# A change to a kernel

A Trainium2 kernel in Tile for eight cores. Each change is traced through the code before it is run; then its result is given, and at the end why.

## The reference

~~~python
import jax, jax.numpy as jnp
from jax import lax
import numpy as np
D_MODEL = 1024
BATCH = 1
SEQ = 1024
DEPTH = 1
MIX_WIDTH = D_MODEL
ATTN_WIDTH = MIX_WIDTH // 2
RET_WIDTH = MIX_WIDTH - ATTN_WIDTH
HEAD_DIM = 64
N_Q_HEADS = ATTN_WIDTH // HEAD_DIM
N_KV_HEADS = 2
GQA_GROUP = N_Q_HEADS // N_KV_HEADS
WINDOW = 128
BLOCK = 128
RET_HEADS = 4
RET_DK = RET_WIDTH // RET_HEADS
RET_DV = RET_WIDTH // RET_HEADS
CHUNK = 128
D_FF = 4 * D_MODEL
EPS = 1e-6
NEG_INF = -1e30
IN_SPLITS = (ATTN_WIDTH, N_KV_HEADS * HEAD_DIM, N_KV_HEADS * HEAD_DIM, RET_HEADS * RET_DK, RET_HEADS * RET_DK, RET_HEADS * RET_DV, RET_WIDTH)
IN_WIDTH = ATTN_WIDTH + 2 * N_KV_HEADS * HEAD_DIM + 2 * RET_HEADS * RET_DK + RET_HEADS * RET_DV + RET_WIDTH
kernel_name = 'hybrid_swa_sink_retention_adaln_block'
def rms_norm(x, gain):
    xf = x.astype(jnp.float32)
    y = xf * lax.rsqrt(jnp.mean(xf * xf, axis=-1, keepdims=True) + EPS)
    return (y * gain.astype(jnp.float32)).astype(x.dtype)
def alibi_slopes(n):
    return jnp.exp2(-8.0 * jnp.arange(1, n + 1, dtype=jnp.float32) / n)
def with_previous_block(t):
    prev = jnp.concatenate([jnp.zeros_like(t[:, :1]), t[:, :-1]], axis=1)
    return jnp.concatenate([prev, t], axis=2)
def sliding_window_sink_attention(q, k, v, q_gain, k_gain, sinks):
    b, s = q.shape[0], q.shape[1]
    nb = s // BLOCK
    q = rms_norm(q, q_gain).reshape(b, nb, BLOCK, N_KV_HEADS, GQA_GROUP, HEAD_DIM)
    k = with_previous_block(rms_norm(k, k_gain).reshape(b, nb, BLOCK, N_KV_HEADS, HEAD_DIM))
    v = with_previous_block(v.reshape(b, nb, BLOCK, N_KV_HEADS, HEAD_DIM))
    scores = jnp.einsum('bnqkgd,bnskd->bnkgqs', q, k, preferred_element_type=jnp.float32) * (HEAD_DIM ** -0.5)
    q_pos = jnp.arange(BLOCK)[:, None]
    k_pos = jnp.arange(2 * BLOCK)[None, :]
    dist = q_pos + BLOCK - k_pos
    valid = (dist >= 0) & (dist < WINDOW)
    valid = valid[None] & ((jnp.arange(nb)[:, None, None] > 0) | (k_pos[None] >= BLOCK))
    bias = -alibi_slopes(N_Q_HEADS)[:, None, None] * dist.astype(jnp.float32)
    scores = scores + bias.reshape(N_KV_HEADS, GQA_GROUP, BLOCK, 2 * BLOCK)
    scores = jnp.where(valid[None, :, None, None], scores, NEG_INF)
    sink = jnp.broadcast_to(sinks.astype(jnp.float32).reshape(N_KV_HEADS, GQA_GROUP, 1, 1), scores.shape[:-1] + (1,))
    probs = jax.nn.softmax(jnp.concatenate([scores, sink], axis=-1), axis=-1)[..., :-1]
    out = jnp.einsum('bnkgqs,bnskd->bnqkgd', probs.astype(v.dtype), v)
    return out.reshape(b, s, ATTN_WIDTH)
def multiscale_retention(q, k, v, g, norm_gain):
    b, s = q.shape[0], q.shape[1]
    nc = s // CHUNK
    f32 = jnp.float32
    qc = q.astype(f32).reshape(b, nc, CHUNK, RET_HEADS, RET_DK)
    kc = k.astype(f32).reshape(b, nc, CHUNK, RET_HEADS, RET_DK) * (RET_DK ** -0.5)
    vc = v.astype(f32).reshape(b, nc, CHUNK, RET_HEADS, RET_DV)
    log_gamma = jnp.log1p(-jnp.exp2(-5.0 - jnp.arange(RET_HEADS, dtype=f32)))
    idx = jnp.arange(CHUNK, dtype=f32)
    rel = idx[:, None] - idx[None, :]
    decay_in = jnp.where(rel >= 0, jnp.exp(log_gamma[:, None, None] * jnp.maximum(rel, 0.0)), 0.0)
    q_decay = jnp.exp(log_gamma[None, :] * (idx[:, None] + 1.0))
    k_decay = jnp.exp(log_gamma[None, :] * (CHUNK - 1.0 - idx[:, None]))
    chunk_decay = jnp.exp(log_gamma * CHUNK)
    inner = jnp.einsum('bnihd,bnjhd->bnhij', qc, kc) * decay_in
    o_inner = jnp.einsum('bnhij,bnjhe->bnihe', inner, vc)
    kv = jnp.einsum('bnjhd,bnjhe->bnhde', kc * k_decay[:, :, None], vc)
    def step(state, kv_n):
        return chunk_decay[None, :, None, None] * state + kv_n, state
    _, prev = lax.scan(step, jnp.zeros((b, RET_HEADS, RET_DK, RET_DV), f32), jnp.moveaxis(kv, 1, 0))
    prev = jnp.moveaxis(prev, 0, 1)
    o_cross = jnp.einsum('bnihd,bnhde->bnihe', qc, prev) * q_decay[:, :, None]
    o = (o_inner + o_cross).reshape(b, s, RET_HEADS, RET_DV)
    mu = jnp.mean(o, axis=-1, keepdims=True)
    var = jnp.mean(jnp.square(o - mu), axis=-1, keepdims=True)
    o = ((o - mu) * lax.rsqrt(var + EPS)).reshape(b, s, RET_WIDTH) * norm_gain.astype(f32)
    return (jax.nn.silu(g.astype(f32)) * o).astype(q.dtype)
def hybrid_layer(x, c_act, norm1_g, norm2_g, w_ada, b_ada, w_in, q_norm_g, k_norm_g, sinks, ret_norm_g, w_out, w_mlp1, w_mlp2):
    b, s = x.shape[0], x.shape[1]
    ada = (c_act @ w_ada + b_ada)[:, None, :]
    shift1, scale1, gate1, shift2, scale2, gate2 = jnp.split(ada, 6, axis=-1)
    h = rms_norm(x, norm1_g) * (1.0 + scale1) + shift1
    proj = h @ w_in
    offsets = np.cumsum(IN_SPLITS)[:-1].tolist()
    aq, ak, av, rq, rk, rv, rg = jnp.split(proj, offsets, axis=-1)
    attn = sliding_window_sink_attention(
        aq.reshape(b, s, N_Q_HEADS, HEAD_DIM),
        ak.reshape(b, s, N_KV_HEADS, HEAD_DIM),
        av.reshape(b, s, N_KV_HEADS, HEAD_DIM),
        q_norm_g, k_norm_g, sinks)
    ret = multiscale_retention(
        rq.reshape(b, s, RET_HEADS, RET_DK),
        rk.reshape(b, s, RET_HEADS, RET_DK),
        rv.reshape(b, s, RET_HEADS, RET_DV),
        rg, ret_norm_g)
    mixed = jnp.concatenate([attn.astype(x.dtype), ret.astype(x.dtype)], axis=-1) @ w_out
    x = x + gate1 * mixed
    h = rms_norm(x, norm2_g) * (1.0 + scale2) + shift2
    x = x + gate2 * (jnp.square(jax.nn.relu(h @ w_mlp1)) @ w_mlp2)
    return x
def setup_float32(seed: int = 0) -> dict:
    key = jax.random.key(0)
    ks = jax.random.split(key, 14)
    f32 = jnp.float32
    def normal(k, shape, scale):
        return jax.random.normal(k, shape, f32) * scale
    return {
        'x': normal(ks[0], (BATCH, SEQ, D_MODEL), 1.0),
        'c': normal(ks[1], (BATCH, D_MODEL), 1.0),
        'norm1_g': 1.0 + normal(ks[2], (DEPTH, D_MODEL), 0.05),
        'norm2_g': 1.0 + normal(ks[3], (DEPTH, D_MODEL), 0.05),
        'w_ada': normal(ks[4], (DEPTH, D_MODEL, 6 * D_MODEL), 0.5 * D_MODEL ** -0.5),
        'b_ada': normal(ks[5], (DEPTH, 6 * D_MODEL), 0.02),
        'w_in': normal(ks[6], (DEPTH, D_MODEL, IN_WIDTH), D_MODEL ** -0.5),
        'q_norm_g': 1.0 + normal(ks[7], (DEPTH, HEAD_DIM), 0.05),
        'k_norm_g': 1.0 + normal(ks[8], (DEPTH, HEAD_DIM), 0.05),
        'sinks': normal(ks[9], (DEPTH, N_Q_HEADS), 0.5),
        'ret_norm_g': 1.0 + normal(ks[10], (DEPTH, RET_WIDTH), 0.05),
        'w_out': normal(ks[11], (DEPTH, MIX_WIDTH, D_MODEL), MIX_WIDTH ** -0.5),
        'w_mlp1': normal(ks[12], (DEPTH, D_MODEL, D_FF), D_MODEL ** -0.5),
        'w_mlp2': normal(ks[13], (DEPTH, D_FF, D_MODEL), D_FF ** -0.5),
    }
def reference_float32(x, c, norm1_g, norm2_g, w_ada, b_ada, w_in, q_norm_g, k_norm_g, sinks, ret_norm_g, w_out, w_mlp1, w_mlp2):
    c_act = jax.nn.silu(c)
    for layer in range(DEPTH):
        x = hybrid_layer(x, c_act, norm1_g[layer], norm2_g[layer], w_ada[layer], b_ada[layer], w_in[layer],
                         q_norm_g[layer], k_norm_g[layer], sinks[layer], ret_norm_g[layer], w_out[layer],
                         w_mlp1[layer], w_mlp2[layer])
    return x
_drawn_inputs = setup_float32
def setup_float32(seed=0):
    import zlib
    import numpy as np
    out = dict(_drawn_inputs(seed))
    spreads = {}
    factors = {'norm1_g': 3.787,
     'q_norm_g': 8.0,
     'k_norm_g': 8.0,
     'sinks': 200.0,
     'ret_norm_g': 7.364,
     'norm2_g': 8.0}
    for name, (base, spread) in spreads.items():
        noise = np.random.default_rng([zlib.crc32(name.encode()), seed]).standard_normal(out[name].shape)
        drawn = base * np.exp(spread * noise) if base else spread * noise
        out[name] = __import__('jax').numpy.asarray(drawn.astype(out[name].dtype))
    for name, factor in factors.items():
        out[name] = (out[name] * factor).astype(out[name].dtype)
    return out
def setup_inputs():
    return {k: jnp.asarray(v).astype(jnp.bfloat16) for k, v in setup_float32(0).items()}
def reference(**inputs):
    out = reference_float32(**{k: v.astype(jnp.float32) for k, v in inputs.items()})
    return jax.tree.map(lambda v: v.astype(jnp.bfloat16), out)
~~~

## The kernel

This version passes the check below.

~~~python
import numpy as np
import ml_dtypes
from concourse import bass, mybir
from concourse.libnrt import (
    PhysicalAddress,
    get_dma_mask_from_physical,
    logical_to_physical_core_id,
)
from concourse.kernels.custom_comms.operand import DstId, remote_transfer
BF = mybir.dt.bfloat16
F32 = mybir.dt.float32
ACT = mybir.ActivationFunctionType
OP = mybir.AluOpType
AX = mybir.AxisListType
P = 128
D = 1024
EPS = 1e-6
def input_shard_spec():
    pair = ("core_a", "core_b")
    every = ("core_a", "core_b", "hbm")
    return {
        "x": (None, pair, None),
        "c": (None, every),
        "w_ada": (None, every, None),
        "w_mlp1": (None, None, "hbm"),
        "w_mlp2": (None, "hbm", None),
    }
def _tables():
    q = np.arange(P)[:, None]
    k = np.arange(2 * P)[None, :]
    dist = q + P - k
    dist_t = np.where((dist >= 0) & (dist < P), dist, 1e35).astype(np.float32)
    j = np.arange(P)[:, None]
    i = np.arange(P)[None, :]
    tri = (i >= j).astype(np.float32)
    first = np.full((P, P), 1e35, np.float32)
    cb = np.zeros((8, P, 6 * P), np.float32)
    for r in range(8):
        cb[r] = np.concatenate([first if r < 2 else dist_t[:, :P], dist_t, tri, np.ones((P, P), np.float32), tri], axis=1)
    cb = cb.astype(ml_dtypes.bfloat16)
    eye = np.eye(P, dtype=np.float32).astype(ml_dtypes.bfloat16)
    cf = np.zeros((8, P, 16), np.float64)
    pos = np.arange(P)
    for r in range(8):
        pair, c = divmod(r, 2)
        for b in range(2):
            n = 2 * pair + b
            for h in range(2):
                lg = np.log1p(-np.exp2(-5.0 - (2 * c + h)))
                cf[r, :, b * 2 + h] = P ** -0.5 * np.exp(-lg * (P * n + pos + 1))
                cf[r, :, 4 + b * 2 + h] = np.exp(lg * (P * n + pos + 1))
        for hh in range(4):
            cf[r, :, 8 + hh] = -np.exp2(-(4.0 * c + hh + 1))
    return eye, cb, cf.astype(np.float32)
def _route(src_logical, dst_logical, node):
    ps = logical_to_physical_core_id(src_logical, node, trn_type="TRN2")
    pd = logical_to_physical_core_id(dst_logical, node, trn_type="TRN2")
    return ps, pd, get_dma_mask_from_physical(ps, pd)
def _arm_count():
    table = [
        sorted(_route(b + r, b + d, node) for b in range(0, 128, 8) for r in range(8) for d in range(8))
        for node in (0, 1)
    ]
    by_phys = [
        {logical_to_physical_core_id(lg, node, trn_type="TRN2"): lg % 8 for lg in range(128)}
        for node in (0, 1)
    ]
    return 128 if table[0] == table[1] and by_phys[0] == by_phys[1] else 512
def kernel(tc, ins, outs):
    nc = tc.nc
    out = outs[0]
    n_arms = _arm_count()
    eye_np, cb_np, cf_np = _tables()
    eye_d = nc.inline_tensor(eye_np, name="k_eye")
    cb_d = nc.inline_tensor(cb_np, name="k_cb")
    cf_d = nc.inline_tensor(cf_np, name="k_cf")
    def send(cc, plan, engines=(mybir.EngineType.Pool,), extra=None):
        for arm in tc.SwitchCoreId(list(engines), n=n_arms):
            r = arm.logical % 8
            base = arm.logical - r
            taken, transfers = 0, []
            routes = []
            for dst_rank, n_eng, src, dst, sem in plan(r):
                pd = logical_to_physical_core_id(base + dst_rank, arm.node_id_4 & 1, trn_type="TRN2")
                routes.append((get_dma_mask_from_physical(arm.pa.phys, pd), pd, n_eng, src, dst, sem))
            routes.sort(key=lambda route: bin(route[0]).count("1"))
            for reach, pd, n_eng, src, dst, sem in routes:
                free = reach & ~taken
                mine = [e for e in range(16) if free >> e & 1][:n_eng]
                assert len(mine) == n_eng
                mask = sum(1 << e for e in mine)
                taken |= mask
                pa = PhysicalAddress.from_phys(pd)
                transfers.append(
                    remote_transfer(
                        dst_ids=[DstId(rid=pa.rid, pnc=pa.pnc)],
                        dma_engine_mask=mask,
                        remote_sem=sem.sem,
                        src=src,
                        dst=dst,
                    )
                )
            cc.remote_dma_fused(transfers)
            if extra is not None:
                extra(r)
    with (
        tc.sbuf_pool(name="one", bufs=1) as one,
        tc.sbuf_pool(name="two", bufs=2) as two,
        tc.psum_pool(name="pmm", bufs=3) as pmm,
        tc.psum_pool(name="psc", bufs=2) as psc,
        tc.psum_pool(name="ptp", bufs=2) as ptp,
        tc.psum_pool(name="poo", bufs=1) as poo,
    ):
        def sb(name, shape, dt=BF):
            return one.tile(list(shape), dt, name=name)
        def ps_mm():
            return pmm.tile([P, 512], F32, name="mm")
        def ps_sc():
            return psc.tile([P, 512], F32, name="sc")
        def ps_tp():
            return ptp.tile([P, 8, P], BF, name="tp")
        def ps_oo():
            return poo.tile([P, 512], F32, name="oo")
        ada1_r = sb("ada1_r", [P, 8, 16], F32)
        ada2_r = sb("ada2_r", [P, 8, 32], F32)
        halo = sb("halo", [P, 192])
        u_r = sb("u_r", [P, 4, 256])
        pp_r = [sb(f"pp_r{i}", [P, 512]) for i in range(2)]
        h2_peer = sb("h2_peer", [P, 8, P])
        pb_r = [sb(f"pb_r{i}", [P, 512]) for i in range(2)]
        pieces = [(0, 512), (512, 256), (768, 256)]
        y_r = [sb(f"y_r{i}", [P, 8, n]) for i, (_, n) in enumerate(pieces)]
        shared = [ada1_r, ada2_r, halo, u_r, *pp_r, h2_peer, *pb_r, *y_r]
        nc.scalar.preload_act_table_set("natural_log_exp_and_others")
        c_sb = sb("c_sb", [P, 1])
        nc.scalar.dma_start(out=c_sb[:], in_=ins["c"].rearrange("o p -> p o"))
        ap1 = sb("ap1", [P, 2048])
        nc.sync.dma_start(out=ap1[:], in_=ins["w_ada"][0, :, 0:2048])
        v1 = sb("v1", [56, P])
        nc.scalar.dma_start(out=v1[0:48, :], in_=ins["b_ada"].rearrange("o (r p) -> (o r) p", p=P))
        nc.scalar.dma_start(out=v1[48:56, :], in_=ins["norm1_g"].rearrange("o (r p) -> (o r) p", p=P))
        x_sb = sb("x_sb", [P, 2, D])
        for b in range(2):
            nc.sync.dma_start(out=x_sb[:, b, :], in_=ins["x"][0, b * P : (b + 1) * P, :])
        eye = sb("eye", [P, P])
        nc.scalar.dma_start(out=eye[:], in_=eye_d[:, :])
        core_s = nc.sync.partition_id() % 2
        core_v = nc.vector.partition_id() % 2
        pid_a = nc.scalar.partition_id()
        core_a = pid_a % 2
        win = sb("wslot", [P, 11264])
        wa = win[:, 0:3072].rearrange("p (t c) -> p t c", t=8)
        wk = win[:, 3072:7168].rearrange("p (t c) -> p t c", t=8)
        wq = win[:, 7168:9216].rearrange("p (t c) -> p t c", t=8)
        wg = win[:, 9216:11264].rearrange("p (t c) -> p t c", t=8)
        w_in = ins["w_in"][0].rearrange("(t p) c -> p t c", p=P)
        for t in range(0, 8, 4):
            for lo, col in ((256, 512), (320, 640)):
                nc.sync.dma_start(
                    out=wa[:, t : t + 4, lo : lo + 64], in_=w_in[:, t : t + 4, bass.ds(core_s * 64 + col, 64)]
                )
            for u in (t, t + 2):
                nc.sync.dma_start(out=wa[:, u : u + 2, 0:256], in_=w_in[:, u : u + 2, bass.ds(core_s * 256, 256)])
        v2 = sb("v2", [12, P])
        nc.scalar.dma_start(out=v2[8:9, 0:64], in_=ins["q_norm_g"][:, :])
        nc.scalar.dma_start(out=v2[9:10, 0:64], in_=ins["k_norm_g"][:, :])
        nc.scalar.dma_start(out=v2[8:9, 64:128], in_=ins["q_norm_g"][:, :])
        nc.scalar.dma_start(out=v2[9:10, 64:128], in_=ins["k_norm_g"][:, :])
        nc.scalar.dma_start(
            out=v2[10:12, :], in_=ins["ret_norm_g"][:, bass.ds(core_a * 256, 256)].rearrange("o (r p) -> (o r) p", p=P)
        )
        nc.scalar.dma_start(out=v2[0:8, :], in_=ins["norm2_g"].rearrange("o (r p) -> (o r) p", p=P))
        cf = sb("cf", [P, 16], F32)
        nc.scalar.dma_start(out=cf[:], in_=cf_d[bass.ds(pid_a, 1), :, :].rearrange("o p k -> (o p) k"))
        cb = sb("cb", [P, 768])
        nc.scalar.dma_start(out=cb[:], in_=cb_d[bass.ds(pid_a, 1), :, :].rearrange("o p k -> (o p) k"))
        snk = sb("snk", [P, 4])
        nc.scalar.dma_start(out=snk[:], in_=ins["sinks"][:, bass.ds(core_a * 4, 4)].broadcast_to([P, 4]))
        for t in range(0, 8, 2):
            nc.sync.dma_start(out=wk[:, t : t + 2, 0:256], in_=w_in[:, t : t + 2, bass.ds(core_s * 256 + 1280, 256)])
            nc.sync.dma_start(out=wk[:, t : t + 2, 256:512], in_=w_in[:, t : t + 2, bass.ds(core_s * 256 + 1792, 256)])
        for t in range(0, 8, 2):
            nc.sync.dma_start(out=wq[:, t : t + 2, :], in_=w_in[:, t : t + 2, bass.ds(core_s * 256 + 768, 256)])
        for t in range(0, 8, 2):
            nc.sync.dma_start(out=wg[:, t : t + 2, :], in_=w_in[:, t : t + 2, bass.ds(core_s * 256 + 2304, 256)])
        ap2 = sb("aslot", [P, 4096])
        for q in range(8):
            nc.sync.dma_start(out=ap2[:, q * 512 : (q + 1) * 512], in_=ins["w_ada"][0, :, 2048 + q * 512 : 2560 + q * 512])
        wo = sb("wo", [P, 4, D])
        for g in range(2):
            w_out = ins["w_out"][0, bass.ds(core_s * 256 + 512 * g, 256), :].rearrange("(t p) c -> p t c", p=P)
            for t in range(2):
                for hf in range(2):
                    nc.sync.dma_start(
                        out=wo[:, 2 * g + t, hf * 512 : hf * 512 + 512], in_=w_out[:, t, hf * 512 : hf * 512 + 512]
                    )
        x_own = sb("x_own", [P, D])
        nc.sync.dma_start(out=x_own[:], in_=ins["x"][0, bass.ds(core_s * 128, 128), :])
        w1 = sb("w1", [P, 8, 2048])
        w1_d = ins["w_mlp1"][0].rearrange("(t p) c -> p t c", p=P)
        for f in range(0, 2048, 256):
            for t in range(0, 8, 2):
                nc.sync.dma_start(out=w1[:, t : t + 2, f : f + 256], in_=w1_d[:, t : t + 2, f : f + 256])
        w2_d = ins["w_mlp2"][0].rearrange("(t p) c -> p t c", p=P)
        w2a = sb("w2a", [P, 16, 512])
        for t in range(0, 16):
            nc.sync.dma_start(out=w2a[:, t, :], in_=w2_d[:, t, 0:512])
        ident = eye[:]
        dist0 = (cb[:, 0:128], cb[:, 256:384])
        dist1 = (cb[:, 128:256], cb[:, 256:384])
        mask3 = cb[:, 384:768]
        ones_sq = sb("ones_sq", [P, P])
        nc.vector.memset(ones_sq[:], 1.0)
        zeros = sb("zeros", [P, 256])
        nc.vector.memset(zeros[:], 0.0)
        eps_t = sb("eps_t", [P, 1], F32)
        nc.vector.memset(eps_t[:], EPS)
        one_t = sb("one_t", [P, 1], F32)
        nc.vector.memset(one_t[:], 1.0)
        _n = [0]
        def rstd(dst, src, n):
            _n[0] += 1
            tmp = one.tile(list(dst.shape), F32, name=f"lnv{_n[0]}")
            nc.scalar.activation(out=tmp[:], in_=src, func=ACT.Ln, bias=eps_t[: dst.shape[0], :], scale=1.0 / n)
            nc.scalar.activation(out=dst, in_=tmp[:], func=ACT.Exp, scale=-0.5)
        with tc.collective(
            replica_groups=[list(range(8))], shared_outs=[s[:] for s in shared], sems=12
        ) as cc:
            (s_ada1, s_ada2, s_halo, s_u, s_pp0, s_pp1, s_h2, s_pb0, s_pb1, *s_y) = cc.sems
            ce = sb("ce", [P, 1], F32)
            nc.scalar.activation(out=ce[:], in_=c_sb[:], func=ACT.Exp, scale=-1.0)
            nc.vector.tensor_scalar(out=ce[:], in0=ce[:], scalar1=1.0, scalar2=None, op0=OP.add)
            nc.vector.reciprocal(out=ce[:], in_=ce[:])
            cact = sb("cact", [P, 1])
            nc.vector.tensor_tensor(out=cact[:], in0=c_sb[:], in1=ce[:], op=OP.mult)
            v1t = sb("v1t", [P, 56], F32)
            tp = ps_tp()
            nc.tensor.transpose(tp[:, 0, 0:56], v1[:], ident[0:56, 0:56])
            nc.vector.tensor_copy(out=v1t[:], in_=tp[:, 0, 0:56])
            b8 = sb("b8", [P, 48], F32)
            nc.vector.tensor_scalar(out=b8[:], in0=v1t[:, 0:48], scalar1=0.125, scalar2=None, op0=OP.mult)
            for lo in (8, 32):
                nc.vector.tensor_scalar(
                    out=b8[:, lo : lo + 8], in0=b8[:, lo : lo + 8], scalar1=0.125, scalar2=None, op0=OP.add
                )
            pa = ps_mm()
            for s in range(16):
                nc.tensor.matmul(pa[:, s : s + 1], lhsT=ap1[:, s * P : (s + 1) * P], rhs=cact[:], start=True, stop=True)
            ada1_s = sb("ada1_s", [P, 16], F32)
            nc.vector.tensor_tensor(out=ada1_s[:], in0=pa[:, 0:16], in1=b8[:, 0:16], op=OP.add)
            inc = cc.remote_dma_broadcast_einops(ada1_r[:], ada1_s[:], remote_sem=s_ada1, repeat="R p f -> S p R f")
            cc.wait_inc(s_ada1, inc, acquire=[ada1_r[:]])
            hx = sb("hx", [P, 8, 2, P])
            h = sb("h", [P, 8, 2, P])
            ss1 = sb("ss1", [P, 2], F32)
            rs1 = sb("rs1", [P, 2], F32)
            for b in range(2):
                junk = two.tile([P, D], BF, name="junk")
                if b == 0:
                    nc.scalar.activation(out=junk[:], in_=x_sb[:, b, :], func=ACT.Square, accum_out=ss1[:, b : b + 1])
                else:
                    nc.vector.scalar_tensor_tensor(
                        out=junk[:], in0=x_sb[:, b, :], scalar=1.0, in1=x_sb[:, b, :], op0=OP.mult, op1=OP.mult,
                        accum_out=ss1[:, b : b + 1],
                    )
                rstd(rs1[:, b : b + 1], ss1[:, b : b + 1], D)
                dg = two.tile([P, P], BF, name="dg")
                nc.vector.tensor_scalar(out=dg[:], in0=ident, scalar1=rs1[:, b : b + 1], scalar2=None, op0=OP.mult)
                for hf in range(2):
                    px = ps_sc()
                    for j in range(4):
                        t = hf * 4 + j
                        nc.tensor.matmul(
                            px[:, j * P : (j + 1) * P], lhsT=x_sb[:, b, t * P : (t + 1) * P], rhs=dg[:], start=True, stop=True
                        )
                    dst = hx[:, hf * 4 : hf * 4 + 4, b, :]
                    src = px[:].rearrange("p (j r) -> p j r", j=4)
                    if hf == 0:
                        nc.vector.tensor_copy(out=dst, in_=src)
                    else:
                        nc.scalar.copy(out=dst, in_=src)
            ada1 = sb("ada1", [P, 16], F32)
            nc.vector.tensor_reduce(out=ada1[:], in_=ada1_r[:].rearrange("p r s -> p s r"), axis=AX.X, op=OP.add)
            g1 = sb("g1", [P, 8], F32)
            nc.vector.tensor_tensor(out=g1[:], in0=ada1[:, 8:16], in1=v1t[:, 48:56], op=OP.mult)
            pms = [ps_mm() for _ in range(2)]
            for t in range(8):
                nc.vector.tensor_scalar(
                    out=h[:, t], in0=hx[:, t], scalar1=g1[:, t : t + 1], scalar2=ada1[:, t : t + 1], op0=OP.mult, op1=OP.add
                )
                for b in range(2):
                    nc.tensor.matmul(pms[b][:, 0:384], lhsT=h[:, t, b, :], rhs=wa[:, t, :], start=t == 0, stop=t == 7)
            v2t = sb("v2t", [P, 12], F32)
            tp = ps_tp()
            nc.tensor.transpose(tp[:, 0, 0:12], v2[:], ident[0:12, 0:12])
            nc.vector.tensor_copy(out=v2t[:], in_=tp[:, 0, 0:12])
            qkg = sb("qkg", [P, 1], F32)
            nc.vector.scalar_tensor_tensor(
                out=qkg[:], in0=v2t[:, 8:9], scalar=0.125, in1=v2t[:, 9:10], op0=OP.mult, op1=OP.mult
            )
            slope = sb("slope", [P, 4, P])
            for hh in range(4):
                nc.vector.tensor_scalar(
                    out=slope[:, hh, :], in0=ident, scalar1=cf[:, 8 + hh : 9 + hh], scalar2=None, op0=OP.mult
                )
            snkf = sb("snkf", [P, 4], F32)
            nc.vector.tensor_copy(out=snkf[:], in_=snk[:])
            kv_own = [sb(f"kv{b}", [P, 192]) for b in range(2)]
            qts = [sb(f"qt{b}", [P, 2, P]) for b in range(2)]
            for b in (1, 0):
                pm = pms[b]
                sq = two.tile([P, 5, 64], F32, name="sq")
                nc.scalar.activation(out=sq[:], in_=pm[:, 0:320].rearrange("p (h d) -> p h d", d=64), func=ACT.Square)
                ssq = two.tile([P, 5], F32, name="ssq")
                nc.vector.tensor_reduce(out=ssq[:], in_=sq[:], axis=AX.X, op=OP.add)
                rsq = sb(f"rsq{b}", [P, 5], F32)
                rstd(rsq[:], ssq[:], 64)
                qk = two.tile([P, 6, 64], BF, name="qk")
                nc.vector.tensor_tensor(
                    out=qk[:, 0:5, :],
                    in0=pm[:, 0:320].rearrange("p (h d) -> p h d", d=64),
                    in1=rsq[:].unsqueeze(2).broadcast_to([P, 5, 64]),
                    op=OP.mult,
                )
                nc.vector.tensor_copy(out=qk[:, 5, :], in_=qk[:, 4, :])
                nc.scalar.copy(out=kv_own[b][:, 128:192], in_=pm[:, 320:384])
                tp = ps_tp()
                for t in (2, 0, 1):
                    nc.tensor.transpose(tp[:, t, :], qk[:, 2 * t : 2 * t + 2, :].rearrange("p a d -> p (a d)"), ident)
                nc.vector.tensor_copy(out=kv_own[b][:, 0:128], in_=tp[:, 2, :])
                nc.vector.tensor_scalar(out=qts[b][:], in0=tp[:, 0:2, :], scalar1=qkg[:], scalar2=None, op0=OP.mult)
                if b == 1:
                    send(cc, lambda r: [((r + 2) % 8, 8, kv_own[1][:], halo[:], s_halo)])
                    cc.wait_inc(s_halo, 8, acquire=[halo[:]])
            kk = sb("kk", [P, 2, 256])
            vv = sb("vv", [P, 2, 256])
            kt = sb("kt", [P, 2, 256])
            for b in range(2):
                pm = ps_mm()
                for t in range(8):
                    nc.tensor.matmul(pm[:], lhsT=h[:, t, b, :], rhs=wk[:, t, :], start=t == 0, stop=t == 7)
                for hh in range(2):
                    nc.vector.tensor_scalar(
                        out=kk[:, b, hh * P : (hh + 1) * P],
                        in0=pm[:, hh * P : (hh + 1) * P],
                        scalar1=cf[:, b * 2 + hh : b * 2 + hh + 1],
                        scalar2=None,
                        op0=OP.mult,
                    )
                nc.scalar.copy(out=vv[:, b, :], in_=pm[:, 256:512])
            pu = ps_mm()
            for hh in range(2):
                for b in range(2):
                    nc.tensor.matmul(
                        pu[:, hh * P : (hh + 1) * P],
                        lhsT=kk[:, b, hh * P : (hh + 1) * P],
                        rhs=vv[:, b, hh * P : (hh + 1) * P],
                        start=b == 0,
                        stop=b == 1,
                    )
            u_s = sb("u_s", [P, 256])
            nc.scalar.copy(out=u_s[:], in_=pu[:, 0:256])
            send(
                cc,
                lambda r: [
                    (2 * p + r % 2, 4, (u_s if p > r // 2 else zeros)[:], u_r[:, r // 2, :], s_u) for p in range(4)
                ],
            )
            cc.wait_inc(s_u, 16, acquire=[u_r[:]])
            tp = ps_tp()
            for hh in range(2):
                for b in range(2):
                    nc.tensor.transpose(tp[:, hh * 2 + b, :], kk[:, b, hh * P : (hh + 1) * P], ident)
            nc.vector.tensor_copy(out=kt[:].rearrange("p h j -> p (h j)"), in_=tp[:, 0:4, :].rearrange("p a j -> p (a j)"))
            mix = sb("mix", [P, 2, 4, P])
            slot_v = (core_v, 1 - core_v)
            slot_a = (core_a, 1 - core_a)
            def attend(b):
                qt = qts[b]
                prev = halo if b == 0 else kv_own[0]
                own = kv_own[b]
                dist = dist0 if b == 0 else dist1
                mx = sb(f"mx{b}", [P, 4], F32)
                nm = sb(f"nm{b}", [P, 4], F32)
                den = sb(f"den{b}", [P, 4], F32)
                es = sb(f"es{b}", [P, 4], F32)
                pr = two.tile([P, 4, 256], BF, name="pr")
                scs = []
                for par in range(2):
                    sc = ps_sc()
                    scs.append(sc)
                    lo = par * 64
                    for g in range(2):
                        hh = g * 2 + par
                        for half, keys in ((1, own), (0, prev)):
                            o = sc[:, g * 256 + half * 128 : g * 256 + half * 128 + 128]
                            nc.tensor.matmul(o, lhsT=slope[:, hh, :], rhs=dist[half], start=True, stop=False)
                            nc.tensor.matmul(
                                o, lhsT=qt[lo : lo + 64, g, :], rhs=keys[lo : lo + 64, 0:128], start=False, stop=True
                            )
                    nc.vector.tensor_reduce(
                        out=mx[:, par::2], in_=sc[:].rearrange("p (g k) -> p g k", g=2), axis=AX.X, op=OP.max
                    )
                nc.vector.tensor_tensor(out=mx[:], in0=mx[:], in1=snkf[:], op=OP.max)
                nc.vector.tensor_scalar(out=nm[:], in0=mx[:], scalar1=-1.0, scalar2=None, op0=OP.mult)
                nc.vector.tensor_tensor(out=es[:], in0=snkf[:], in1=mx[:], op=OP.subtract)
                for hh in range(4):
                    nc.scalar.activation(
                        out=pr[:, hh, :],
                        in_=scs[hh % 2][:, (hh // 2) * 256 : (hh // 2) * 256 + 256],
                        func=ACT.Exp,
                        bias=nm[:, hh : hh + 1],
                        accum_out=den[:, hh : hh + 1],
                    )
                nc.scalar.activation(out=es[:], in_=es[:], func=ACT.Exp)
                nc.vector.tensor_tensor(out=den[:], in0=den[:], in1=es[:], op=OP.add)
                nc.vector.reciprocal(out=den[:], in_=den[:])
                tp = ps_tp()
                for hh in range(4):
                    for kb in range(2):
                        nc.tensor.transpose(tp[:, hh * 2 + kb, :], pr[:, hh, kb * P : (kb + 1) * P], ident)
                pt = two.tile([P, 8, P], BF, name="pt")
                nc.vector.tensor_copy(out=pt[:, 0:4], in_=tp[:, 0:4])
                nc.scalar.copy(out=pt[:, 4:8], in_=tp[:, 4:8])
                po = ps_oo()
                for hh in range(4):
                    for kb in range(2):
                        nc.tensor.matmul(
                            po[:, hh * 64 : hh * 64 + 64],
                            lhsT=pt[:, hh * 2 + kb, :],
                            rhs=(prev if kb == 0 else own)[:, 128:192],
                            start=kb == 0,
                            stop=kb == 1,
                        )
                ao = two.tile([P, 4, 64], BF, name="ao")
                nc.vector.tensor_tensor(
                    out=ao[:],
                    in0=po[:, 0:256].rearrange("p (h d) -> p h d", d=64),
                    in1=den[:].unsqueeze(2).broadcast_to([P, 4, 64]),
                    op=OP.mult,
                )
                tp = ps_tp()
                for t in range(2):
                    nc.tensor.transpose(tp[:, t, :], ao[:, 2 * t : 2 * t + 2, :].rearrange("p a d -> p (a d)"), ident)
                nc.vector.tensor_copy(
                    out=mix[:, bass.ds(slot_v[b], 1), 0:2, :].rearrange("p o t r -> p (o t) r"), in_=tp[:, 0:2, :]
                )
            rq = sb("rq", [P, 2, 256])
            for hh in range(2):
                pm = ps_mm()
                for t in range(8):
                    nc.tensor.matmul(
                        pm[:, 0:256],
                        lhsT=wq[:, t, hh * P : (hh + 1) * P],
                        rhs=h[:, t].rearrange("p b r -> p (b r)"),
                        start=t == 0,
                        stop=t == 7,
                    )
                nc.scalar.copy(out=rq[:, hh, :], in_=pm[:, 0:256])
            attend(1)
            attend(0)
            sil = []
            for b in range(2):
                pm = ps_mm()
                for t in range(8):
                    nc.tensor.matmul(pm[:, 0:256], lhsT=h[:, t, b, :], rhs=wg[:, t, :], start=t == 0, stop=t == 7)
                gm = two.tile([P, 256], F32, name="gm")
                nc.vector.tensor_scalar(out=gm[:], in0=pm[:, 0:256], scalar1=-44.0, scalar2=None, op0=OP.max)
                ge = two.tile([P, 256], F32, name="ge")
                nc.scalar.activation(out=ge[:], in_=gm[:], func=ACT.Exp, scale=-1.0)
                nc.scalar.activation(out=ge[:], in_=ge[:], func=ACT.Ln, bias=one_t[:])
                nc.scalar.activation(out=ge[:], in_=ge[:], func=ACT.Exp, scale=-1.0)
                sl = sb(f"sil{b}", [P, 256], F32)
                nc.vector.tensor_tensor(out=sl[:], in0=pm[:, 0:256], in1=ge[:], op=OP.mult)
                sil.append(sl)
            st = sb("st", [P, 2, 384])
            for hh in range(2):
                sc = ps_sc()
                nc.tensor.matmul(sc[:, 0:256], lhsT=kt[:, hh, 0:128], rhs=rq[:, hh, :], start=True, stop=True)
                nc.tensor.matmul(sc[:, 256:384], lhsT=kt[:, hh, 128:256], rhs=rq[:, hh, 128:256], start=True, stop=True)
                nc.vector.tensor_tensor(out=st[:, hh, :], in0=sc[:, 0:384], in1=mask3, op=OP.mult)
            for b in range(2):
                po = ps_oo()
                for hh in range(2):
                    o = po[:, hh * P : (hh + 1) * P]
                    q_b = rq[:, hh, b * P : (b + 1) * P]
                    v_h = slice(hh * P, (hh + 1) * P)
                    if b == 0:
                        nc.tensor.matmul(o, lhsT=st[:, hh, 0:128], rhs=vv[:, 0, v_h], start=True, stop=False)
                    else:
                        nc.tensor.matmul(o, lhsT=st[:, hh, 128:256], rhs=vv[:, 0, v_h], start=True, stop=False)
                        nc.tensor.matmul(o, lhsT=st[:, hh, 256:384], rhs=vv[:, 1, v_h], start=False, stop=False)
                    for p in range(4):
                        nc.tensor.matmul(o, lhsT=q_b, rhs=u_r[:, p, v_h], start=False, stop=p == 3)
                bst = two.tile([P, 2, 6], F32, name="bst")
                mv = two.tile([P, 2, 2], F32, name="mv")
                for hh in range(2):
                    nc.vector.bn_stats(out=bst[:, hh, :], in_=po[:, hh * P : (hh + 1) * P])
                    nc.vector.bn_aggr(out=mv[:, hh, :], in_=bst[:, hh, :])
                s_b = cf[:, 4 + 2 * b : 6 + 2 * b]
                var = two.tile([P, 2], F32, name="var")
                nc.vector.tensor_tensor(out=var[:], in0=mv[:, :, 1], in1=s_b, op=OP.mult)
                nc.vector.tensor_tensor(out=var[:], in0=var[:], in1=s_b, op=OP.mult)
                rr = sb(f"rr{b}", [P, 2], F32)
                rstd(rr[:], var[:], 1.0)
                nc.vector.tensor_tensor(out=rr[:], in0=rr[:], in1=s_b, op=OP.mult)
                on = two.tile([P, 256], F32, name="on")
                for hh in range(2):
                    nc.vector.tensor_scalar(
                        out=on[:, hh * P : (hh + 1) * P],
                        in0=po[:, hh * P : (hh + 1) * P],
                        scalar1=mv[:, hh, 0:1],
                        scalar2=rr[:, hh : hh + 1],
                        op0=OP.subtract,
                        op1=OP.mult,
                    )
                ro = two.tile([P, 256], BF, name="ro")
                nc.vector.tensor_tensor(out=ro[:], in0=on[:], in1=sil[b][:], op=OP.mult)
                tp = ps_tp()
                for t in range(2):
                    nc.tensor.transpose(tp[:, t, :], ro[:, t * P : (t + 1) * P], ident)
                    slot = (slot_v, slot_a)[t][b]
                    dst = mix[:, bass.ds(slot, 1), 2 + t, :].rearrange("p o r -> p (o r)")
                    if t == 0:
                        nc.vector.tensor_scalar(out=dst, in0=tp[:, t, :], scalar1=v2t[:, 10:11], scalar2=None, op0=OP.mult)
                    else:
                        nc.scalar.mul(out=dst, in_=tp[:, t, :], mul=v2t[:, 11:12])
            pa = ps_mm()
            for s in range(32):
                nc.tensor.matmul(pa[:, s : s + 1], lhsT=ap2[:, s * P : (s + 1) * P], rhs=cact[:], start=True, stop=True)
            ada2_s = sb("ada2_s", [P, 32], F32)
            nc.vector.tensor_tensor(out=ada2_s[:], in0=pa[:, 0:32], in1=b8[:, 16:48], op=OP.add)
            inc = cc.remote_dma_broadcast_einops(ada2_r[:], ada2_s[:], remote_sem=s_ada2, repeat="R p f -> S p R f")
            cc.wait_inc(s_ada2, inc, acquire=[ada2_r[:]])
            ada2 = sb("ada2", [P, 32], F32)
            nc.vector.tensor_reduce(out=ada2[:], in_=ada2_r[:].rearrange("p r s -> p s r"), axis=AX.X, op=OP.add)
            g2 = sb("g2", [P, 8], F32)
            nc.vector.tensor_tensor(out=g2[:], in0=ada2[:, 16:24], in1=v2t[:, 0:8], op=OP.mult)
            gate = sb("gate", [P, 4, 512])
            for i in range(4):
                pg = ps_mm()
                for j in range(4):
                    col = (i // 2) * 24 + (i % 2) * 4 + j
                    dg = two.tile([P, P], BF, name="dg")
                    nc.vector.tensor_scalar(out=dg[:], in0=ident, scalar1=ada2[:, col : col + 1], scalar2=None, op0=OP.mult)
                    nc.tensor.matmul(pg[:, j * P : (j + 1) * P], lhsT=ones_sq[:], rhs=dg[:], start=True, stop=True)
                nc.scalar.copy(out=gate[:, i, :], in_=pg[:])
            wog = sb("wog", [P, 4, D])
            for t in range(4):
                nc.gpsimd.tensor_tensor(
                    out=wog[:, t, :], in0=wo[:, t, :], in1=gate[:, 0:2, :].rearrange("p h c -> p (h c)"), op=OP.mult
                )
            w2s = sb("wslot", [P, 11264])
            w2 = [w2a, w2s[:, 0:8192].rearrange("p (t c) -> p t c", t=16)]
            for t in range(0, 16):
                nc.sync.dma_start(out=w2[1][:, t, :], in_=w2_d[:, t, 512:1024])
            s_pp = (s_pp0, s_pp1)
            pps = [sb(f"pp{i}", [P, 512]) for i in range(2)]
            for hf in range(2):
                pw = ps_mm()
                for t in range(4):
                    nc.tensor.matmul(
                        pw[:], lhsT=mix[:, 1, t, :], rhs=wog[:, t, hf * 512 : hf * 512 + 512], start=t == 0, stop=t == 3
                    )
                if hf == 0:
                    nc.scalar.copy(out=pps[hf][:], in_=pw[:])
                else:
                    nc.vector.tensor_copy(out=pps[hf][:], in_=pw[:])
                send(cc, lambda r, hf=hf: [(r ^ 1, 16, pps[hf][:], pp_r[hf][:], s_pp[hf])])
                cc.wait_inc(s_pp[hf], 16, acquire=[pp_r[hf][:]])
            ss2 = sb("ss2", [P, 2], F32)
            x1b = sb("x1b", [P, 2, 512])
            x1 = sb("x1", [P, 2, 512], F32)
            pws = []
            for hf in range(2):
                pw = ps_sc()
                pws.append(pw)
                nc.tensor.matmul(pw[:], lhsT=ident, rhs=x_own[:, hf * 512 : hf * 512 + 512], start=True, stop=False)
                for t in range(4):
                    nc.tensor.matmul(
                        pw[:], lhsT=mix[:, 0, t, :], rhs=wog[:, t, hf * 512 : hf * 512 + 512], start=False, stop=False
                    )
            for hf in range(2):
                nc.tensor.matmul(pws[hf][:], lhsT=ident, rhs=pp_r[hf][:], start=False, stop=True)
                junk = two.tile([P, D], BF, name="junk")
                nc.scalar.activation(out=junk[:, 0:512], in_=pws[hf][:], func=ACT.Square, accum_out=ss2[:, hf : hf + 1])
                nc.vector.tensor_copy(out=x1b[:, hf, :], in_=pws[hf][:])
            nc.vector.tensor_tensor(out=ss2[:, 0:1], in0=ss2[:, 0:1], in1=ss2[:, 1:2], op=OP.add)
            rs2 = sb("rs2", [P, 1], F32)
            rstd(rs2[:], ss2[:, 0:1], D)
            dg = two.tile([P, P], BF, name="dg")
            nc.vector.tensor_scalar(out=dg[:], in0=ident, scalar1=rs2[:], scalar2=None, op0=OP.mult)
            h2 = sb("h2", [P, 8, P])
            for hf in range(2):
                px = ps_mm()
                for j in range(4):
                    t = hf * 4 + j
                    nc.tensor.matmul(
                        px[:, j * P : (j + 1) * P], lhsT=x1b[:, hf, j * P : (j + 1) * P], rhs=dg[:], start=True, stop=True
                    )
                    if j % 2 == 0:
                        nc.vector.tensor_scalar(
                            out=h2[:, t, :], in0=px[:, j * P : (j + 1) * P], scalar1=g2[:, t : t + 1],
                            scalar2=ada2[:, 8 + t : 9 + t], op0=OP.mult, op1=OP.add,
                        )
                    else:
                        nc.scalar.activation(
                            out=h2[:, t, :], in_=px[:, j * P : (j + 1) * P], func=ACT.Identity,
                            scale=g2[:, t : t + 1], bias=ada2[:, 8 + t : 9 + t],
                        )
            send(cc, lambda r: [(r ^ 1, 16, h2[:].rearrange("p t r -> p (t r)"), h2_peer[:].rearrange("p t r -> p (t r)"), s_h2)])
            cc.wait_inc(s_h2, 16, acquire=[h2_peer[:]])
            for hf in range(2):
                nc.vector.tensor_copy(out=x1[:, hf, :], in_=pws[hf][:])
            gt_own = sb("aslot", [P, 4096])
            gts = [gt_own[:, i * 2048 : (i + 1) * 2048].rearrange("p (f r) -> p f r", f=16) for i in range(2)]
            for blk, hsrc in ((0, h2), (1, h2_peer)):
                for f in range(0, 16, 2):
                    pm = ps_mm()
                    for k in range(2):
                        for t in range(8):
                            nc.tensor.matmul(
                                pm[:, k * P : (k + 1) * P],
                                lhsT=w1[:, t, (f + k) * P : (f + k + 1) * P],
                                rhs=hsrc[:, t, :],
                                start=t == 0,
                                stop=t == 7,
                            )
                    rl = two.tile([P, 256], F32, name="rl")
                    nc.scalar.activation(out=rl[:], in_=pm[:, 0:256], func=ACT.Relu)
                    nc.vector.tensor_tensor(
                        out=gts[blk][:, f : f + 2, :].rearrange("p f r -> p (f r)"), in0=rl[:], in1=rl[:], op=OP.mult
                    )
            sems_pb = (s_pb0, s_pb1)
            pbs = [sb(f"pb{i}", [P, 512]) for i in range(2)]
            for hf in range(2):
                pm = ps_mm()
                for f in range(16):
                    nc.tensor.matmul(pm[:], lhsT=gts[1][:, f, :], rhs=w2[hf][:, f, :], start=f == 0, stop=f == 15)
                nc.scalar.copy(out=pbs[hf][:], in_=pm[:])
                send(cc, lambda r, hf=hf: [(r ^ 1, 16, pbs[hf][:], pb_r[hf][:], sems_pb[hf])])
                cc.wait_inc(sems_pb[hf], 16, acquire=[pb_r[hf][:]])
            out_v = out[0].rearrange("(r p) d -> p r d", p=P)
            for i, (lo, n) in enumerate(pieces):
                hf, off = divmod(lo, 512)
                pm = ps_mm()
                for f in range(16):
                    nc.tensor.matmul(
                        pm[:, 0:n], lhsT=gts[0][:, f, :], rhs=w2[hf][:, f, off : off + n], start=f == 0, stop=False
                    )
                nc.tensor.matmul(pm[:, 0:n], lhsT=ident, rhs=pb_r[hf][:, off : off + n], start=False, stop=True)
                t2 = two.tile([P, 512], F32, name="t2")
                nc.vector.tensor_tensor(out=t2[:, 0:n], in0=pm[:, 0:n], in1=gate[:, 2 + hf, off : off + n], op=OP.mult)
                y = sb(f"y{i}", [P, n])
                nc.vector.tensor_tensor(out=y[:], in0=t2[:, 0:n], in1=x1[:, hf, off : off + n], op=OP.add)
                def store(r, i=i, lo=lo, n=n):
                    if r == 0:
                        cc.wait_inc(s_y[i], 12 * 8, acquire=[y_r[i][:]])
                        nc.sync.dma_start(out=out_v[:, :, lo : lo + n], in_=y_r[i][:])
                send(
                    cc,
                    lambda r, i=i, y=y: [(0, 16 if r < 4 else 8, y[:], y_r[i][:, r, :], s_y[i])],
                    engines=(mybir.EngineType.Pool, mybir.EngineType.SP),
                    extra=store,
                )
~~~

## The check

Each version is built for the chip and then run in the instruction-level simulator with its race detector on. The run must end, and the outputs must be finite and agree with the reference within bounds. A version can fail by a data race, a semaphore race, a deadlock, NaN or inf, wrong values, a read of memory that it has not written, or a refusal by the build. The simulator fills memory that was never written with NaN and refuses most reads of bytes that still belong to an earlier tile. Tile gives a tile its slot at its first write; tiles of one tag take their slots in the order in which the code first writes them, while other ready work may be reordered; a deadlock over slots is found when the kernel is built. The race detector takes semaphore waits and drains, with what follows from them, as order. Queue order serves between TensorE's matmuls and transposes, except in the row-tile case below; on another engine it does not order a compute instruction's write after an earlier compute instruction's read, whatever the distance. It also counts as data races, when nothing orders them, two engines on one PSUM bank and 32-partition quadrant, reads included; two matmuls from different row tiles of one tiling mode into one bank and quadrant; and two Pool instructions in which different Q7 cores both read or both write the same 16 partitions, the cores being counted from each operand's start partition. A wait on an engine's compute instruction covers its earlier compute instructions. Most reads of SBUF or PSUM bytes last written under another tensor's name are refused, padding included.

## Change 1, to the kernel above

~~~diff
--- before.py
+++ after.py
@@ -37,7 +37,6 @@
     cb = np.zeros((8, P, 6 * P), np.float32)
     for r in range(8):
         cb[r] = np.concatenate([first if r < 2 else dist_t[:, :P], dist_t, tri, np.ones((P, P), np.float32), tri], axis=1)
-    cb = cb.astype(ml_dtypes.bfloat16)
     eye = np.eye(P, dtype=np.float32).astype(ml_dtypes.bfloat16)
     cf = np.zeros((8, P, 16), np.float64)
     pos = np.arange(P)
@@ -51,7 +50,8 @@
                 cf[r, :, 4 + b * 2 + h] = np.exp(lg * (P * n + pos + 1))
         for hh in range(4):
             cf[r, :, 8 + hh] = -np.exp2(-(4.0 * c + hh + 1))
-    return eye, cb, cf.astype(np.float32)
+    packed = np.ascontiguousarray(cb.astype(ml_dtypes.bfloat16)).view(np.float32)
+    return eye, np.concatenate([packed, cf.astype(np.float32)], axis=2)
 def _route(src_logical, dst_logical, node):
     ps = logical_to_physical_core_id(src_logical, node, trn_type="TRN2")
     pd = logical_to_physical_core_id(dst_logical, node, trn_type="TRN2")
@@ -70,10 +70,9 @@
     nc = tc.nc
     out = outs[0]
     n_arms = _arm_count()
-    eye_np, cb_np, cf_np = _tables()
+    eye_np, cb_np = _tables()
     eye_d = nc.inline_tensor(eye_np, name="k_eye")
     cb_d = nc.inline_tensor(cb_np, name="k_cb")
-    cf_d = nc.inline_tensor(cf_np, name="k_cf")
     def send(cc, plan, engines=(mybir.EngineType.Pool,), extra=None):
         for arm in tc.SwitchCoreId(list(engines), n=n_arms):
             r = arm.logical % 8
@@ -100,7 +99,8 @@
                         dst=dst,
                     )
                 )
-            cc.remote_dma_fused(transfers)
+            if transfers:
+                cc.remote_dma_fused(transfers)
             if extra is not None:
                 extra(r)
     with (
@@ -128,14 +128,15 @@
         pp_r = [sb(f"pp_r{i}", [P, 512]) for i in range(2)]
         h2_peer = sb("h2_peer", [P, 8, P])
         pb_r = [sb(f"pb_r{i}", [P, 512]) for i in range(2)]
-        pieces = [(0, 512), (512, 256), (768, 256)]
-        y_r = [sb(f"y_r{i}", [P, 8, n]) for i, (_, n) in enumerate(pieces)]
+        pieces = [(0, 256), (256, 256), (512, 256), (768, 128), (896, 128)]
+        y_r = [sb(f"y_r{i}", [P, 7, n]) for i, (_, n) in enumerate(pieces)]
         shared = [ada1_r, ada2_r, halo, u_r, *pp_r, h2_peer, *pb_r, *y_r]
-        nc.scalar.preload_act_table_set("natural_log_exp_and_others")
         c_sb = sb("c_sb", [P, 1])
         nc.scalar.dma_start(out=c_sb[:], in_=ins["c"].rearrange("o p -> p o"))
+        nc.scalar.preload_act_table_set("natural_log_exp_and_others")
         ap1 = sb("ap1", [P, 2048])
-        nc.sync.dma_start(out=ap1[:], in_=ins["w_ada"][0, :, 0:2048])
+        for q in range(4):
+            nc.sync.dma_start(out=ap1[:, q * 512 : (q + 1) * 512], in_=ins["w_ada"][0, :, q * 512 : (q + 1) * 512])
         v1 = sb("v1", [56, P])
         nc.scalar.dma_start(out=v1[0:48, :], in_=ins["b_ada"].rearrange("o (r p) -> (o r) p", p=P))
         nc.scalar.dma_start(out=v1[48:56, :], in_=ins["norm1_g"].rearrange("o (r p) -> (o r) p", p=P))
@@ -146,8 +147,9 @@
         nc.scalar.dma_start(out=eye[:], in_=eye_d[:, :])
         core_s = nc.sync.partition_id() % 2
         core_v = nc.vector.partition_id() % 2
-        pid_a = nc.scalar.partition_id()
-        core_a = pid_a % 2
+        pid_p = nc.gpsimd.partition_id()
+        core_p = pid_p % 2
+        core_a = nc.scalar.partition_id() % 2
         win = sb("wslot", [P, 11264])
         wa = win[:, 0:3072].rearrange("p (t c) -> p t c", t=8)
         wk = win[:, 3072:7168].rearrange("p (t c) -> p t c", t=8)
@@ -162,20 +164,21 @@
             for u in (t, t + 2):
                 nc.sync.dma_start(out=wa[:, u : u + 2, 0:256], in_=w_in[:, u : u + 2, bass.ds(core_s * 256, 256)])
         v2 = sb("v2", [12, P])
-        nc.scalar.dma_start(out=v2[8:9, 0:64], in_=ins["q_norm_g"][:, :])
-        nc.scalar.dma_start(out=v2[9:10, 0:64], in_=ins["k_norm_g"][:, :])
-        nc.scalar.dma_start(out=v2[8:9, 64:128], in_=ins["q_norm_g"][:, :])
-        nc.scalar.dma_start(out=v2[9:10, 64:128], in_=ins["k_norm_g"][:, :])
-        nc.scalar.dma_start(
-            out=v2[10:12, :], in_=ins["ret_norm_g"][:, bass.ds(core_a * 256, 256)].rearrange("o (r p) -> (o r) p", p=P)
+        for row, name in ((8, "q_norm_g"), (9, "k_norm_g")):
+            nc.gpsimd.dma_start(
+                out=v2[row : row + 1, :].rearrange("o (a d) -> o a d", a=2),
+                in_=ins[name][:, :].unsqueeze(1).broadcast_to([1, 2, 64]),
+            )
+        tab = sb("tab", [P, 400], F32)
+        nc.gpsimd.dma_start(out=tab[:], in_=cb_d[bass.ds(pid_p, 1), :, :].rearrange("o p k -> (o p) k"))
+        cb = tab[:, 0:384].bitcast(BF)
+        cf = tab[:, 384:400]
+        snk = sb("snk", [P, 4])
+        nc.gpsimd.dma_start(out=snk[:], in_=ins["sinks"][:, bass.ds(core_p * 4, 4)].broadcast_to([P, 4]))
+        nc.gpsimd.dma_start(
+            out=v2[10:12, :], in_=ins["ret_norm_g"][:, bass.ds(core_p * 256, 256)].rearrange("o (r p) -> (o r) p", p=P)
         )
-        nc.scalar.dma_start(out=v2[0:8, :], in_=ins["norm2_g"].rearrange("o (r p) -> (o r) p", p=P))
-        cf = sb("cf", [P, 16], F32)
-        nc.scalar.dma_start(out=cf[:], in_=cf_d[bass.ds(pid_a, 1), :, :].rearrange("o p k -> (o p) k"))
-        cb = sb("cb", [P, 768])
-        nc.scalar.dma_start(out=cb[:], in_=cb_d[bass.ds(pid_a, 1), :, :].rearrange("o p k -> (o p) k"))
-        snk = sb("snk", [P, 4])
-        nc.scalar.dma_start(out=snk[:], in_=ins["sinks"][:, bass.ds(core_a * 4, 4)].broadcast_to([P, 4]))
+        nc.gpsimd.dma_start(out=v2[0:8, :], in_=ins["norm2_g"].rearrange("o (r p) -> (o r) p", p=P))
         for t in range(0, 8, 2):
             nc.sync.dma_start(out=wk[:, t : t + 2, 0:256], in_=w_in[:, t : t + 2, bass.ds(core_s * 256 + 1280, 256)])
             nc.sync.dma_start(out=wk[:, t : t + 2, 256:512], in_=w_in[:, t : t + 2, bass.ds(core_s * 256 + 1792, 256)])
@@ -224,9 +227,12 @@
             nc.scalar.activation(out=tmp[:], in_=src, func=ACT.Ln, bias=eps_t[: dst.shape[0], :], scale=1.0 / n)
             nc.scalar.activation(out=dst, in_=tmp[:], func=ACT.Exp, scale=-0.5)
         with tc.collective(
-            replica_groups=[list(range(8))], shared_outs=[s[:] for s in shared], sems=12
+            replica_groups=[list(range(8))], shared_outs=[s[:] for s in shared], sems=14
         ) as cc:
             (s_ada1, s_ada2, s_halo, s_u, s_pp0, s_pp1, s_h2, s_pb0, s_pb1, *s_y) = cc.sems
+            warm = ps_oo()
+            for _ in range(12):
+                nc.tensor.matmul(warm[:, 0:256], lhsT=ones_sq[:], rhs=zeros[:], start=True, stop=True)
             ce = sb("ce", [P, 1], F32)
             nc.scalar.activation(out=ce[:], in_=c_sb[:], func=ACT.Exp, scale=-1.0)
             nc.vector.tensor_scalar(out=ce[:], in0=ce[:], scalar1=1.0, scalar2=None, op0=OP.add)
@@ -547,7 +553,7 @@
                 nc.scalar.copy(out=gate[:, i, :], in_=pg[:])
             wog = sb("wog", [P, 4, D])
             for t in range(4):
-                nc.gpsimd.tensor_tensor(
+                nc.vector.tensor_tensor(
                     out=wog[:, t, :], in0=wo[:, t, :], in1=gate[:, 0:2, :].rearrange("p h c -> p (h c)"), op=OP.mult
                 )
             w2s = sb("wslot", [P, 11264])
@@ -655,11 +661,12 @@
                 nc.vector.tensor_tensor(out=y[:], in0=t2[:, 0:n], in1=x1[:, hf, off : off + n], op=OP.add)
                 def store(r, i=i, lo=lo, n=n):
                     if r == 0:
-                        cc.wait_inc(s_y[i], 12 * 8, acquire=[y_r[i][:]])
-                        nc.sync.dma_start(out=out_v[:, :, lo : lo + n], in_=y_r[i][:])
+                        nc.sync.dma_start(out=out_v[:, 0, lo : lo + n], in_=y[:])
+                        cc.wait_inc(s_y[i], 16 * 3 + 8 * 4, acquire=[y_r[i][:]])
+                        nc.sync.dma_start(out=out_v[:, 1:8, lo : lo + n], in_=y_r[i][:])
                 send(
                     cc,
-                    lambda r, i=i, y=y: [(0, 16 if r < 4 else 8, y[:], y_r[i][:, r, :], s_y[i])],
+                    lambda r, i=i, y=y: [(0, 16 if r < 4 else 8, y[:], y_r[i][:, r - 1, :], s_y[i])] if r else [],
                     engines=(mybir.EngineType.Pool, mybir.EngineType.SP),
                     extra=store,
                 )
~~~

### Trace

1. Hunks in diff order.
   - `_tables` packs bf16 `cb` as float32 words beside `cf`; one inline tensor `k_cb` replaces two.
   - `send` skips `remote_dma_fused` on an empty list.
   - `pieces` goes from three to five, and `y_r` has 7 slots instead of 8.
   - The table preload moves behind the `c_sb` load.
   - `ap1` loads in four parts.
   - `pid_p` and `core_p` appear; `core_a` is recomputed.
   - `v2`, `tab` and `snk` load from the Pool queue; `cb` and `cf` become views of `tab`.
   - `sems` goes from 12 to 14.
   - Twelve `warm` matmuls go into tag `oo`.
   - `wog` moves to VectorE.
   - `store` writes rank 0's own `y` directly and waits for 80; the send uses slot `r - 1` and skips rank 0.

2. Packing. `cb` is [8,128,768] bf16; `.view(np.float32)` on a contiguous last axis gives [8,128,384]. Adding `cf` [8,128,16] on axis 2 gives [8,128,400], which matches `tab = sb("tab", [P, 400], F32)` and the row picked by `bass.ds(pid_p, 1)`. Could a pair of bf16 values form a NaN word? The values are 0 to 127, 1.0 and 1e35, all finite bf16, so the upper half never has an all-ones exponent. A pair with a zero upper half is a float32 subnormal, but source and destination dtypes are equal, so the DMA is a plain copy. No bit is altered.

3. Views. `tab[:, 0:384].bitcast(BF)` is 768 bf16 columns. `dist0` takes 0:128 and 256:384, `dist1` takes 128:256 and 256:384, and `mask3` takes 384:768; these are the old column positions. `cf = tab[:, 384:400]` is float32 and starts at byte 1536, a multiple of 4. Its readers `cf[:, 8 + hh : 9 + hh]`, `cf[:, b * 2 + hh : ...]` and `cf[:, 4 + 2 * b : 6 + 2 * b]` stay below 16. One DMA writes all 400 columns under the name `tab`, so every view reads bytes of its own tensor.

4. Are all bytes of `v2` written before `nc.tensor.transpose(tp[:, 0, 0:12], v2[:], ...)`? Rows 8 and 9: the destination is [1,2,64] and the source [1,64] becomes [1,1,64], then [1,2,64] with a repeated source. The Trainium skill's DMA page allows a source to repeat; the destination names each element once. Rows 10 and 11 come from `ret_norm_g` at `core_p * 256`, and rows 0 to 7 from `norm2_g`. That is twelve full rows with no overlap. None of these loads transposes, so issuing from the Pool queue is legal.

5. Old names. `pid_a` was read only by the removed `cf` and `cb` loads and the old `core_a`; `core_a` remains for `slot_a`, from `nc.scalar`. `cf_d` and `cf_np` have no other reader. The offsets used by Pool loads come from `nc.gpsimd.partition_id()`, so each queue still uses its own register. Nothing dangles.

6. `ap1` parts: q=0 covers 0:512, q=1 covers 512:1024, q=3 covers 1536:2048. The readers s=0..15 use columns 0:2048, all covered. The moved preload has no ACTIVATE before it, since the first one is on `ce`.

7. Warm matmuls. `warm = ps_oo()` takes the single `oo` bank. Operands: `ones_sq` [128,128] and `zeros` [128,256], both memset on VectorE earlier, so both are written. The output is 256 fp32 columns in one bank, with `start=True, stop=True` each trip. Does the next `oo` tile deadlock or read stale data? `warm` has no reader, so its release depends on the twelve matmuls only. `attend(1)` writes its `po` columns 0:256 with a fresh `start` per 64-column group and reads 0:256. The groups run one after another, with kb=0 then kb=1 inside each, so a later `start` never hits a half-open group. The bank count is 3+2+2+1=8, unchanged.

8. `wog` on VectorE: `wo[:, t, :]` and `gate[:, 0:2, :]` are both [128,1024] bf16 in SBUF from partition 0, so the quadrant hazard of two inputs does not arise. Its consumers are the `pw` matmuls, whose waits Tile makes from the data dependence. `gate[:, 2 + hf]` is read elsewhere and is untouched.

9. Semaphore names: nine explicit ones plus `*s_y` take 14 − 9 = 5, equal to five pieces. Each `s_y[i]` is used for one piece only.

10. Pieces through the loop: i=0 gives lo=0, hf 0, off 0, n=256. i=2 gives lo=512, hf 1, off 0. i=4 gives lo=896, hf 1, off 384, n=128, ending at 512. `w2[hf]`, `pb_r[hf]`, `gate` and `x1` are each 512 wide, so no index runs over. The five ranges cover 0:1024 exactly. `y0` to `y4` are separate tiles.

11. Senders. r=1 writes slot 0, r=4 slot 3, r=7 slot 6, all inside `[P, 7, n]`. The condition binds to the whole list, so r=0 gives `[]`, and `transfers` is empty and skipped. Count at rank 0: ranks 1 to 3 give 16 each, ranks 4 to 7 give 8 each, which is 48 + 32 = 80, and the wait asks for `16 * 3 + 8 * 4` = 80. The old 96 was 16 × 4 + 8 × 4 with rank 0's own 16 included, so both counts are consistent.

12. Could the wait on rank 0 block a peer? By then rank 0's `pb` sends, queued on Pool, come earlier in the code than the first `store`, and the peers' `y` sends need nothing further from rank 0. SP holds no later weight loads. The wait is met.

13. The new read `nc.sync.dma_start(out=out_v[:, 0, ...], in_=y[:])`: `store` takes `y` by closure, but `send` calls `extra(r)` inside the same trip, so it is the current `y{i}`. VectorE writes `y`, and SP is among the switch's engines, so Tile gives the dependence its wait. Output blocks 0 and 1:8 are disjoint, and slot k of `y_r` goes to block k+1, matching `r - 1`. For r=0, Pool's arm is now empty; SP's arms for r≠0 already had no body. How the switch emits an empty arm is not printed.

14. Space: `y_r` shrinks from 16384 to 14336 bytes per partition, `tab` at 1600 replaces 1536 + 64, and `y` totals stay at 2048. There is no growth.

15. Weighing: no fault was found in counts, shapes, initialisation or order. The riskiest access is rank 0's direct store of `y`, closed by the data dependence on VectorE's add and the in-trip call of `extra(r)`; next is the count of 80, closed by 48 + 32. What is left is unprinted builder behaviour for the empty Pool arm and the bitcast. The forecast is a pass.

Verdict before the run: it passes the check (chance of passing: 88 in 100).

### Result

The version passed the check.

## Why change 1 passed

A near version produced NaN or inf:

~~~text
concourse.bass_interp.WorkerFailure: Worker process crashed during simulation: 1 (exit code 1), 2 (exit code 1), 3 (exit code 1), 4 (exit code 1), 5 (exit code 1), 6 (exit code 1), 7 (exit code 1), 8 (exit code 1)
Worker 1 raised bass_rust.NonfiniteError: k_cb has 5 nan elements, 0.0048828125%
(The other workers' errors are in this exception's `raised`, and on stderr.)
~~~

From that version to this one:

~~~diff
--- before.py
+++ after.py
@@ -51,6 +51,6 @@
         for hh in range(4):
             cf[r, :, 8 + hh] = -np.exp2(-(4.0 * c + hh + 1))
-    cf = np.ascontiguousarray(cf.astype(np.float32)).view(ml_dtypes.bfloat16)
-    return eye, np.concatenate([cb.astype(ml_dtypes.bfloat16), cf], axis=2)
+    packed = np.ascontiguousarray(cb.astype(ml_dtypes.bfloat16)).view(np.float32)
+    return eye, np.concatenate([packed, cf.astype(np.float32)], axis=2)
 def _route(src_logical, dst_logical, node):
     ps = logical_to_physical_core_id(src_logical, node, trn_type="TRN2")
@@ -170,7 +170,8 @@
                 in_=ins[name][:, :].unsqueeze(1).broadcast_to([1, 2, 64]),
             )
-        cb = sb("cb", [P, 800])
-        nc.gpsimd.dma_start(out=cb[:], in_=cb_d[bass.ds(pid_p, 1), :, :].rearrange("o p k -> (o p) k"))
-        cf = cb[:, 768:800].bitcast(F32)
+        tab = sb("tab", [P, 400], F32)
+        nc.gpsimd.dma_start(out=tab[:], in_=cb_d[bass.ds(pid_p, 1), :, :].rearrange("o p k -> (o p) k"))
+        cb = tab[:, 0:384].bitcast(BF)
+        cf = tab[:, 384:400]
         snk = sb("snk", [P, 4])
         nc.gpsimd.dma_start(out=snk[:], in_=ins["sinks"][:, bass.ds(core_p * 4, 4)].broadcast_to([P, 4]))
~~~

The place most likely to break was the merged constant table. The rule behind the message: elements of `k_cb` that are NaN in the dtype of the view through which an instruction or a DMA reads them stop the run; the load from `cb_d` has no bitcast, so here that is the declared dtype.

The near version declared the table bf16 and viewed the float32 `cf` as bf16 pairs. Every `cf` value is finite, so its upper half is a finite bf16. The lower half is arbitrary mantissa bits, and some patterns read as NaN. The message's "5 nan elements, 0.0048828125%" fits: 5 / 102400, and 128 × 800 = 102400, one rank's slice. The message names no index, but elimination leaves only the low halves of `cf`: the 768 columns of `cb` hold finite values, and the upper half of a finite float32 is a finite bf16.

This version reverses the view: `packed = np.ascontiguousarray(cb.astype(ml_dtypes.bfloat16)).view(np.float32)`. A float32 is NaN or inf only if its upper half has an all-ones exponent, and that half is a finite bf16 (0 to 127, or 1e35). `cf` stays float32. `cb = tab[:, 0:384].bitcast(BF)` recovers the same 768 columns. The chip was not run.

The output path also holds. Rank 0 stores its own `y`, peers fill slots 0 to 6, and 16 × 3 + 8 × 4 = 80 matches the announced count.

The trace in hindsight. Step 2 decided it: it asked whether a packed bf16 pair could form a NaN word and closed that by the upper half's exponent. Step 11's 48 + 32 = 80 recounts correctly, as do step 14's 16384, 14336 and 1600.

On step 12's question: `cc.wait_inc` declares a count and holds no engine by itself; here the dependent read of `y_r` waits. Step 13 left rank 0's empty Pool arm, and step 15 the bitcast, to unprinted builder behaviour; the pass settles both for the build and simulator. Step 15 ranked the direct store of `y` as riskiest, while the near run shows the packing was the fragile place.

To carry over. When constants of two dtypes are merged into one table, check in which dtype each DMA or instruction reads the table, which is the declared one only where the read takes no bitcast: finite bf16 pairs viewed as float32 stay finite, while the low halves of finite float32 values viewed as bf16 can be NaN.
